# A change to a kernel

A Trainium2 kernel in Tile. Each change is traced through the code before it is run; then its result is given, and at the end why.

## The reference

~~~python
import math
import jax, jax.numpy as jnp
from jax import lax
import numpy as np
D_MODEL = 1024
BATCH = 1
SEQ = 2048
DEPTH = 1
D_MIX = D_MODEL
GLA_WIDTH = D_MIX // 2
GLA_HEADS = 4
GLA_DK = GLA_WIDTH // 2 // GLA_HEADS
GLA_DV = GLA_WIDTH // GLA_HEADS
GLA_RANK = 16
GLA_TAU = 16.0
GLA_CHUNK = 64
DSA_WIDTH = D_MIX - GLA_WIDTH
DSA_HEADS = 8
DSA_DH = DSA_WIDTH // DSA_HEADS
DSA_PATTERN = ((128, 1), (512, 4), (2048, 16))
DSA_BLOCK = 128
REL_BUCKETS = 32
REL_MAX_DIST = 2048
D_FF = 4 * D_MODEL
EPS = 1e-6
NEG = -1e30
IN_SPLITS = (
    GLA_HEADS * GLA_DK,
    GLA_HEADS * GLA_DK,
    GLA_WIDTH,
    GLA_WIDTH,
    GLA_RANK,
    DSA_WIDTH,
    DSA_WIDTH,
    DSA_WIDTH,
)
D_IN = sum(IN_SPLITS)
kernel_name = "hymba_gla_dilated_swa_block"
def rmsnorm(x, g):
    xf = x.astype(jnp.float32)
    y = xf * lax.rsqrt(jnp.mean(xf * xf, axis=-1, keepdims=True) + EPS)
    return (y * g.astype(jnp.float32)).astype(x.dtype)
def t5_bucket(dist):
    max_exact = REL_BUCKETS // 2
    n = np.maximum(dist, 0)
    large = max_exact + (np.log(np.maximum(n, 1) / max_exact)
                         / math.log(REL_MAX_DIST / max_exact)
                         * (REL_BUCKETS - max_exact)).astype(np.int32)
    large = np.minimum(large, REL_BUCKETS - 1)
    return np.where(n < max_exact, n, large).astype(np.int32)
def gla_mixer(q, k, v, glog):
    B, S, H, dk = q.shape
    dv = v.shape[-1]
    C = GLA_CHUNK
    n = S // C
    f32 = jnp.float32
    q = (q.astype(f32) * dk ** -0.5).reshape(B, n, C, H, dk)
    k = k.astype(f32).reshape(B, n, C, H, dk)
    v = v.astype(f32).reshape(B, n, C, H, dv)
    b = jnp.cumsum(glog.astype(f32).reshape(B, n, C, H, dk), axis=2)
    b_last = b[:, :, -1]
    q_dec = q * jnp.exp(b)
    k_inv = k * jnp.exp(-b)
    k_end = k * jnp.exp(b_last[:, :, None] - b)
    causal = jnp.tril(jnp.ones((C, C), dtype=bool))
    att = jnp.einsum('bnihk,bnjhk->bnhij', q_dec, k_inv)
    att = jnp.where(causal, att, 0.0)
    o_intra = jnp.einsum('bnhij,bnjhv->bnihv', att, v)
    inc = jnp.einsum('bnjhk,bnjhv->bnhkv', k_end, v)
    def step(state, inp):
        decay, upd = inp
        return decay[..., None] * state + upd, state
    _, s_prev = lax.scan(step, jnp.zeros((B, H, dk, dv), f32),
                         (jnp.exp(b_last).swapaxes(0, 1), inc.swapaxes(0, 1)))
    s_prev = s_prev.swapaxes(0, 1)
    o_inter = jnp.einsum('bnihk,bnhkv->bnihv', q_dec, s_prev)
    return (o_intra + o_inter).reshape(B, S, H, dv)
def dilated_branch(q, k, v, rel_bias, window, dilation):
    B, S, H, Dh = q.shape
    L = DSA_BLOCK
    span = window // dilation
    unit = dilation * L
    Sp = -(-S // unit) * unit
    n = Sp // dilation
    nb = n // L
    f32 = jnp.float32
    def to_sub(t):
        t = jnp.pad(t, ((0, 0), (0, Sp - S), (0, 0), (0, 0)))
        return t.reshape(B, n, dilation, H, Dh).transpose(0, 2, 3, 1, 4)
    def band(t):
        tb = jnp.pad(t, ((0, 0), (0, 0), (0, 0), (L, 0), (0, 0))).reshape(B, dilation, H, nb + 1, L, Dh)
        return jnp.concatenate([tb[:, :, :, :-1], tb[:, :, :, 1:]], axis=4)
    qb = to_sub(q).reshape(B, dilation, H, nb, L, Dh)
    kb = band(to_sub(k))
    vb = band(to_sub(v))
    steps = L + np.arange(L)[:, None] - np.arange(2 * L)[None, :]
    in_band = (steps >= 0) & (steps <= span)
    key_idx = np.arange(nb)[:, None, None] * L + np.arange(2 * L)[None, None, :] - L
    mask = jnp.asarray(in_band[None] & (key_idx >= 0))
    bias = jnp.transpose(rel_bias[t5_bucket(steps * dilation)], (2, 0, 1)).astype(f32)
    s = jnp.einsum('bdhcqe,bdhcke->bdhcqk', qb, kb).astype(f32) + bias[:, None]
    s = jnp.where(mask, s, NEG)
    m = jnp.max(s, axis=-1, keepdims=True)
    p = jnp.exp(s - m)
    den = jnp.sum(p, axis=-1, keepdims=True)
    o = jnp.einsum('bdhcqk,bdhcke->bdhcqe', p, vb.astype(f32)) / den
    lse = (m + jnp.log(den))[..., 0]
    o = o.reshape(B, dilation, H, n, Dh).transpose(0, 3, 1, 2, 4).reshape(B, Sp, H, Dh)[:, :S]
    lse = lse.reshape(B, dilation, H, n).transpose(0, 3, 1, 2).reshape(B, Sp, H)[:, :S]
    return o, lse
def dilated_mixer(q, k, v, rel_bias):
    q = q * DSA_DH ** -0.5
    outs, lses = [], []
    for window, dilation in DSA_PATTERN:
        o, lse = dilated_branch(q, k, v, rel_bias, window, dilation)
        outs.append(o)
        lses.append(lse)
    w = jax.nn.softmax(jnp.stack(lses, axis=0), axis=0)
    return jnp.sum(w[..., None] * jnp.stack(outs, axis=0), axis=0)
def setup_inputs(seed: int = 0) -> dict:
    key = jax.random.key(seed)
    ks = jax.random.split(key, 16)
    f32 = jnp.float32
    nrm = lambda k, shape, scale: jax.random.normal(k, shape, f32) * scale
    return {
        "x": jax.random.normal(ks[0], (BATCH, SEQ, D_MODEL), f32),
        "attn_norm_g": 1.0 + nrm(ks[1], (DEPTH, D_MODEL), 0.02),
        "w_in": nrm(ks[2], (DEPTH, D_MODEL, D_IN), D_MODEL ** -0.5),
        "gla_gate_w2": nrm(ks[3], (DEPTH, GLA_RANK, GLA_HEADS * GLA_DK), GLA_RANK ** -0.5),
        "gla_gate_b": nrm(ks[4], (DEPTH, GLA_HEADS * GLA_DK), 0.1),
        "gla_norm_g": 1.0 + nrm(ks[5], (DEPTH, GLA_WIDTH), 0.02),
        "rel_bias": nrm(ks[6], (REL_BUCKETS, DSA_HEADS), 0.1),
        "w_out": nrm(ks[7], (DEPTH, D_MIX, D_MODEL), D_MIX ** -0.5),
        "mlp_norm_g": 1.0 + nrm(ks[8], (DEPTH, D_MODEL), 0.02),
        "w_ff1": nrm(ks[9], (DEPTH, D_MODEL, D_FF), D_MODEL ** -0.5),
        "w_ff2": nrm(ks[10], (DEPTH, D_FF, D_MODEL), D_FF ** -0.5),
        "final_norm_g": 1.0 + nrm(ks[11], (D_MODEL,), 0.02),
    }
def reference(x, attn_norm_g, w_in, gla_gate_w2, gla_gate_b, gla_norm_g, rel_bias,
              w_out, mlp_norm_g, w_ff1, w_ff2, final_norm_g):
    B, S, _ = x.shape
    split_at = [int(i) for i in np.cumsum(IN_SPLITS)[:-1]]
    h = x
    for l in range(DEPTH):
        nx = rmsnorm(h, attn_norm_g[l])
        proj = jnp.einsum('bsd,dp->bsp', nx, w_in[l])
        gq, gk, gv, gr, glow, dq, dk_, dv_ = jnp.split(proj, split_at, axis=-1)
        gate_pre = (jnp.einsum('bsr,rk->bsk', glow, gla_gate_w2[l]) + gla_gate_b[l]).astype(jnp.float32)
        glog = jax.nn.log_sigmoid(gate_pre) / GLA_TAU
        o_a = gla_mixer(gq.reshape(B, S, GLA_HEADS, GLA_DK),
                        gk.reshape(B, S, GLA_HEADS, GLA_DK),
                        gv.reshape(B, S, GLA_HEADS, GLA_DV),
                        glog.reshape(B, S, GLA_HEADS, GLA_DK))
        o_a = o_a * lax.rsqrt(jnp.mean(o_a * o_a, axis=-1, keepdims=True) + EPS)
        o_a = o_a * gla_norm_g[l].astype(jnp.float32).reshape(GLA_HEADS, GLA_DV)
        o_a = o_a.reshape(B, S, GLA_WIDTH) * jax.nn.silu(gr.astype(jnp.float32))
        o_b = dilated_mixer(dq.reshape(B, S, DSA_HEADS, DSA_DH),
                            dk_.reshape(B, S, DSA_HEADS, DSA_DH),
                            dv_.reshape(B, S, DSA_HEADS, DSA_DH),
                            rel_bias).reshape(B, S, DSA_WIDTH)
        mixed = jnp.concatenate([o_a, o_b], axis=-1).astype(h.dtype)
        h = h + jnp.einsum('bsm,md->bsd', mixed, w_out[l])
        nm = rmsnorm(h, mlp_norm_g[l])
        a = jnp.square(jax.nn.relu(jnp.einsum('bsd,df->bsf', nm, w_ff1[l])))
        h = h + jnp.einsum('bsf,fd->bsd', a, w_ff2[l])
    return rmsnorm(h, final_norm_g)
_drawn_inputs = setup_inputs
def setup_inputs(seed=0):
    import zlib
    import numpy as np
    out = dict(_drawn_inputs(seed))
    spreads = {}
    factors = {'attn_norm_g': 2.97,
     'gla_gate_b': 3.05,
     'gla_norm_g': 6.558,
     'rel_bias': 6.869,
     'mlp_norm_g': 10.689,
     'final_norm_g': 7.989}
    for name, (base, spread) in spreads.items():
        noise = np.random.default_rng([zlib.crc32(name.encode()), seed]).standard_normal(out[name].shape)
        drawn = base * np.exp(spread * noise) if base else spread * noise
        out[name] = __import__('jax').numpy.asarray(drawn.astype(out[name].dtype))
    for name, factor in factors.items():
        out[name] = (out[name] * factor).astype(out[name].dtype)
    return out
~~~

## The kernel

This version passes the check below. Parts that the changes do not touch are left out, as marked.

~~~python
import math
from contextlib import ExitStack
import numpy as np
import concourse.bass as bass
import concourse.tile as tile
from concourse import mybir
from concourse.masks import make_identity
F32 = mybir.dt.float32
FR = mybir.dt.float32r
I32 = mybir.dt.int32
AF = mybir.ActivationFunctionType
OP = mybir.AluOpType
AX = mybir.AxisListType
S = 2048
D = 1024
NT = S // 128
HT = NT // 2
CH = D // 128
FF = 4096
EPS = 1e-6
BIG = 3e38
NEG = 1e30
GQ, GK, GV, GR, DQ, DK, DV = 0, 256, 512, 1024, 1552, 2064, 2576
DIL = (1, 4, 16)
SLOT = 2112
W1AT = 12
AHEAD, LAG = 3, 2
OTHER = [7, 9, 10, 11, 12, 13] + [14 * k + n for k in (1, 2, 3) for n in (0, 6, 10, 11, 12, 13)]
G0, GE = 8, 56
RELOAD = (10, 11, 12)
BANKS = {"a": 2, "c": 3, "d": 2, "o": 1}
def emit(tc, a, stop=99):
    nc = tc.nc
    V, A, G, T, SP = nc.vector, nc.scalar, nc.gpsimd, nc.tensor, nc.sync
    es = ExitStack()
    const = es.enter_context(tc.tile_pool(name="const", bufs=1))
    up = es.enter_context(tc.tile_pool(name="up", bufs=1))
    psum = es.enter_context(tc.tile_pool(name="psum", bufs=1, space=bass.MemoryType.PSUM))
    dram = es.enter_context(tc.tile_pool(name="dram", bufs=1, space=bass.MemoryType.DRAM))
    def ps(tag):
        return psum.tile([128, 512], F32, name="ps_" + tag, tag=tag, bufs=BANKS[tag])
    def slot(name, dt=F32, n=SLOT):
        return up.tile([128, SLOT], dt, name=name, tag="u", bufs=25)[:, :n]
    def view(t, shape):
        n = int(np.prod(shape))
        names = "abcd"[:len(shape)]
        return t[:, :n].rearrange(f"p ({' '.join(names)}) -> p {' '.join(names)}", **dict(zip(names, shape)))
    def bcast_row(ap, n):
        return bass.AP(tensor=ap.tensor, offset=ap.offset, ap=[[0, 128], [1, n]])
    def mm3(out, sh, sl, mh, ml, first, last):
        T.matmul(out, sh, mh, start=first, stop=False)
        T.matmul(out, sl, mh, start=False, stop=False)
        T.matmul(out, sh, ml, start=False, stop=last)
    def token_rows(ap, c, row, width=D):
        return bass.AP(tensor=ap.tensor, offset=ap.offset + c * 128 * row,
                       ap=[[row, 16], [16 * row, 8], [1, width]])
    A.preload_act_table_set("natural_log_exp_and_others")
    ident = const.tile([128, 128], F32, name="ident")
    make_identity(nc, ident)
    perm = const.tile([128, 128], F32, name="perm")
# ... lines 61 to 63 left out
    eps = const.tile([128, 1], F32, name="eps")
    V.memset(eps, EPS)
    stats = const.tile([128, 48], F32, name="stats")
    stat_at = [0]
    def stat(n=1):
        if stat_at[0] + n > 48:
            stat_at[0] = 0
        s = stats[:, stat_at[0]:stat_at[0] + n]
        stat_at[0] += n
        return s
    def rstd_of(ssq, width, n=1, bias=eps):
        r = stat(n)
        A.activation(r, ssq, AF.Ln, bias=bias, scale=1.0 / width)
        A.activation(r, r, AF.Exp, scale=-0.5)
        return r
    def normed(src, dst, g):
        ss = stat()
        A.activation(dst, src, AF.Square, accum_out=ss)
        r = rstd_of(ss, D)
        V.scalar_tensor_tensor(dst, src, r, g, op0=OP.mult, op1=OP.mult)
    def split_transposed(src, dst, tags="cd"):
        for q in range(2):
            pv = view(ps(tags[q]), (4, 128))
            for k in range(4):
                T.transpose(pv[:, k, :], src[:, (4 * q + k) * 128:(4 * q + k + 1) * 128], ident)
            oh, ol = dst(q)
            A.activation(oh, pv, AF.Copy)
            V.tensor_tensor(ol, pv, oh.bitcast(F32), op=OP.subtract)
    def T_slots(name, n):
        return [[[view(slot(f"{name}{b}{q}{i}", FR), (4, 512)) for i in range(2)] for q in range(2)] for b in range(n)]
    def T_of(m, t):
        return lambda q: [m[t // 4][q][i][:, :, t % 4 * 128:t % 4 * 128 + 128] for i in range(2)]
    def T_at(m, c, b, cols=slice(0, 512)):
        return [m[b][c // 4][i][:, c % 4, cols] for i in range(2)]
    def log_sigmoid(e, p):
        A.activation(e, p, AF.Abs)
        A.activation(e, e, AF.Exp, scale=-1.0)
        A.activation(e, e, AF.Ln, bias=1.0)
        V.scalar_tensor_tensor(e, p, 0.0, e, op0=OP.min, op1=OP.subtract)
    gqD = dram.tile([2, 128, S], F32, name="gqD")
    gkD = dram.tile([2, 128, S], F32, name="gkD")
    gvD = dram.tile([S, 512], F32, name="gvD")
    srD = dram.tile([S, 512], F32, name="srD")
    glD = dram.tile([S, 256], F32, name="glD")
    qD = [dram.tile([128, 2, S], F32, name=f"qD{p}") for p in range(4)]
    kD = [dram.tile([128, 2, S], F32, name=f"kD{p}") for p in range(4)]
    vD = dram.tile([S, 512], F32, name="vD")
    vN = dram.tile([S, 512], F32, name="vN")
    boD = [[dram.tile([S, 132], F32, name=f"boD{p}_{b}") for b in range(2)] for p in range(4)]
    mixD = dram.tile([S, D], F32, name="mixD")
    hD = dram.tile([S, D], F32, name="hD")
    hTD = dram.tile([2, 7, 128, 4, 512], F32, name="hTD")
    actD = dram.tile([7, 2, FF // 256, 128, 512], F32, name="actD")
    tD = dram.tile([2, FF // 256, 128, 512], F32, name="tD")
    rowD = dram.tile([8, 3, 384], F32, name="rowD")
    rbD = [dram.tile([8, 128, 384], F32, name=f"rbD{d}") for d in range(3)]
# ... lines 120 to 123 left out
    GP = 1056
# ... lines 125 to 128 left out
    def stage():
        stg_at[0] = (stg_at[0] + 1) % 4
        return stg_ring[:, stg_at[0]]
    groups = [("dv", DV, 256), ("gr", GR, 264), ("dq", DQ, 128), ("dk", DK, 128), ("dq", DQ + 256, 128),
              ("dk", DK + 256, 128), ("gq", GQ, 128), ("gk", GK, 128), ("gv", GV, 256)]
    NG = len(groups)
# ... lines 135 to 140 left out
    TF = {j: [slot(f"tb{j}", FR) for _ in range(2 if j < 7 else 1)] for j in order}
    xt = slot("xt")
    TB = {j: [view(t, (4, 512)) for t in TF[j]] for j in order}
    xs = [t[:, D * q:D * q + D] for t in (xp, bp) for q in range(2)] + [c21[:, :D], last[:, :D]]
    xs += [xt[:, D * q:D * q + D] for q in range(2)]
    nTD = dram.tile([7, 128, 4, 512], F32, name="nTD")
    def load_w(g, n, k):
        if g < 2 * NG:
            _, c0, w = groups[g % NG]
            SP.dma_start(raws[n][:, k, :, :w], w_in[:, 4 * k:4 * k + 4, c0 + n * w:c0 + n * w + w])
    def comb(at, w):
        t = view(combs[at % 3], (2, 4, max(w, 256)))
        return [t[:, q, :, :w] for q in range(2)]
# ... lines 154 to 181 left out
    def gate(glow, t):
        gT = gTs[t % 2]
        V.memset(gT, 1.0)
        pt = ps("d")
        T.transpose(pt[:16, :128], glow, ident)
        V.tensor_copy(gT[:16], pt[:16, :128])
        pg = ps("d")[:, :256]
        T.matmul(pg, gT, w2b, start=True, stop=True)
        e = stage()[:, :256]
        log_sigmoid(e, pg)
        SP.dma_start(glD[t * 128:t * 128 + 128], e)
    def outputs(g):
        return (c11, (c12, c22)[g % 2], c21, (c22, c12)[g % 2])
# ... lines 195 to 231 left out
    def product(at, i):
# ... lines 233 to 236 left out
        B, W = TB[j], comb(at, w)
# ... lines 238 to 277 left out
    def bias_rows():
        rb, oh, rbo = xp[:33, :8], view(xp[:33, 8:], (3, 384)), view(bp[:8], (3, 384))
        SP.dma_start(rb[:32], a["rel_bias"])
        V.memset(rb[32:33], NEG)
        V.tensor_scalar(rb[:32], rb[:32], -1.0, None, op0=OP.mult)
        SP.dma_start(oh, a["c_onehot"])
        for d in range(3):
            p = ps("o")
            T.matmul(p[:8, :384], rb, oh[:, d], start=True, stop=True)
            V.tensor_copy(rbo[:, d], p[:8, :384])
        SP.dma_start(rowD, rbo)
    def spread_bias(d, h):
        row = rowD[h:, d]
        tc.keep_in_program_order(
            SP.dma_start(rbD[d][h:h + 2].rearrange("h p n -> p h n"),
                         bass.AP(tensor=row.tensor, offset=row.offset, ap=[[0, 128], [3 * 384, 2], [1, 384]])))
    def split(hi, lo, src):
        A.activation(hi, src, AF.Copy)
        V.tensor_tensor(lo, src, hi.bitcast(F32), op=OP.subtract)
    def x_load(t, dst):
        SP.dma_start(dst, x2[t * 128:t * 128 + 128])
    X = {}
    def x_stat(t):
        ss = stat()
        A.activation(TF[4][0][:, :D], xs[t], AF.Square, accum_out=ss)
        X[t] = rstd_of(ss, D)
    def x_scale(t):
        for cs in (slice(0, 512), slice(512, D)) if t == 0 else (slice(0, D),):
            V.scalar_tensor_tensor(xs[t][:, cs], xs[t][:, cs], X[t], gB[:, cs], op0=OP.mult, op1=OP.mult)
    def transposed(xt, last=None, pin=False, by=ident):
        out = []
        for q in range(2):
            pv = view(ps("cd"[q]), (4, 128))
            for k in range(4):
                of = xt[:, (4 * q + k) * 128:(4 * q + k + 1) * 128]
                ins = T.transpose(pv[:, k, :], last if last is not None and 4 * q + k == 7 else of, by)
                if pin and q + k == 0:
                    tc.keep_in_program_order(ins)
            out.append(pv)
        return out
    def parts(j, i):
        return [v[:, :, i * 128:i * 128 + 128] for v in TB[j]]
    def kept(t, pv):
        for q in range(2):
            A.activation(view(xs[t][:, 512 * q:], (4, 128)), pv[q], AF.Copy)
# ... lines 323 to 335 left out
    def sixth_sum(i):
        b21, t2 = [view(xs[k][:, 512:], (4, 128)) for k in (i, i + 4)]
        V.tensor_tensor(b21, b21, t2, op=OP.subtract)
        split(*parts(4, i), b21)
    def last_sums(i):
        b11, t2 = view(xs[i], (4, 128)), view(xs[i + 4][:, 512:], (4, 128))
        V.tensor_tensor(b11, t2, b11, op=OP.subtract)
        if i == 3:
            TF[7].append(slot("tb7", FR))
            TB[7].append(view(TF[7][1], (4, 512)))
# ... lines 346 to 373 left out
    def pin(ins, h):
        if h == 0:
            tc.keep_in_program_order(ins)
    def load_head(h):
        pr, hh = divmod(h, 2)
        t = pairs[h] = [slot("qs", FR, S)]
        pin(SP.dma_start(t[0].bitcast(F32), qD[pr][64 * hh:64 * hh + 64].rearrange("r d s -> (r d) s")), h)
        yield
        for part in range(2):
            t.append(slot(f"k{part + 1}", FR, S))
            rows = kD[pr][64 * hh:64 * hh + 64, part]
            pin(SP.dma_start(t[-1].bitcast(F32), bass.AP(tensor=rows.tensor, offset=rows.offset,
                                                         ap=[[2 * S, 64], [0, 2], [1, S]])), h)
            yield
    def reload(n):
        j, cs = order[n // 2], slice(1024 * (n % 2), 1024 * (n % 2) + 1024)
        t = (xp, bp)[n // 2 % 2][:, cs]
        SP.dma_start(t, nTD[j - 1].rearrange("p c s -> p (c s)")[:, cs])
        def rest():
            hi, lo = [v[:, cs] for v in TF[j]]
            tc.keep_in_program_order(A.activation(hi, t, AF.Copy))
            V.tensor_tensor(lo, t, hi.bitcast(F32), op=OP.subtract)
            if n + 4 < 14:
                back.append(reload(n + 4))
        return rest
# ... lines 399 to 422 left out
        def turned(t):
            return transposed(xs[t], by=perm)
# ... lines 425 to 464 left out
        for at in (0, 1):
# ... lines 466 to 483 left out
        for at in (2, 3, 4):
# ... lines 485 to 500 left out
    for at in range(5, len(jobs)):
# ... lines 502 to 504 left out
        if at in (7 * NG - 7, 7 * NG - 6):
# ... lines 506 to 511 left out
        if at in OTHER:
# ... lines 513 to 515 left out
        if at in (len(jobs) - 13, len(jobs) - 10, len(jobs) - 9):
# ... lines 517 to 524 left out
    def load_v(pr, br, later=lambda n, f, *args: f(*args)):
# ... lines 526 to 537 left out
        return vt
    nb = [None, None, None]
    def load_bias(d):
        n = 256 if d < 2 else 128
# ... lines 542 to 557 left out
    def pack_q(h, br, part):
        if part == 0:
            packed[h, br] = slot("qp", FR, S)
        src, dst = pairs[h][0], packed[h, br]
        if br == 1:
            dst = dst[:, 512 * part:512 * part + 512].rearrange("e (r i) -> e i r", r=4)
            src = src[:, 512 * part:512 * part + 512].rearrange("e (i r) -> e i r", r=4)
        else:
            dst = dst.rearrange("e (r i) -> e r i", r=16)[:, 4 * part:4 * part + 4]
            src = src.rearrange("e (i r) -> e r i", r=16)[:, 4 * part:4 * part + 4]
        G.tensor_copy(dst, src)
    def windows(br, n):
        step = (1, 4, 1)[br]
        if br == 2:
            return (n, [0]) if n < 15 else (n - 1, [1])
        return (n, [0]) if n < step else (n - step, [0, 1])
    def k_cols(t, br, first):
        if br == 0:
            return t[:, 128 * first:128 * first + 256]
        if br == 1:
            b, r = divmod(first, 4)
            return t.rearrange("p (x r i) -> p r x i", r=4, i=8)[:, r, 16 * b:16 * b + 32, :]
        return t.rearrange("p (x r i) -> p r x i", r=16, i=8)[:, first:first + 2]
    turn = [0]
    ring = {}
    def work(name):
        i = ring.get(name, 0)
        ring[name] = (i + 1) % 4
        return ring[name + "s"][:, i]
    class Unit:
        def __init__(self, b, ns):
            self.b, self.ns = b, ns
            self.blocks = []
        def scores(self):
# ... lines 592 to 594 left out
            O = self.b.O
            pe = work("pe")
            each = 2 if br < 2 else 1
            for at in range(0, len(self.ns), 2):
                sp = ps("c")
                rest = []
                for e, n in enumerate(self.ns[at:at + 2]):
                    first, used = windows(br, n)
                    q, s = qs[:, 128 * n:128 * n + 128], sp[:, 256 * e:256 * e + 256]
                    T.matmul(s, q, k_cols(k1, br, first), start=True, stop=False)
                    yield
                    T.matmul(s, q, k_cols(k2, br, first), start=False, stop=True)
                    w = 128 * len(used)
                    s = s[:, 128 * used[0]:128 * used[0] + w]
                    p = pe[:, 128 * each * (at + e):128 * each * (at + e) + w]
                    rest.append((n, s, p, w, used, first))
                    if e == 0:
                        yield
                for n, s, p, w, used, first in rest:
                    bias = nb[br][:, h, :] if w == 256 or br == 2 else nb[br][:, h, 128:]
                    nm = O[:, n, 130 + h % 2:131 + h % 2]
                    V.tensor_tensor_reduce(p, s, bias, scale=1.0, scalar=BIG, op0=OP.add, op1=OP.min, accum_out=nm)
                    A.activation(p, p, AF.Exp, bias=nm, scale=-1.0)
                    for i, u in enumerate(used):
                        self.blocks.append((p[:, 128 * i:128 * i + 128], n,
                                            first + ((1, 4, 1)[br] if br < 2 else 1) * u, u == used[0], u == used[-1]))
                yield
        def transpose(self):
# ... lines 623 to 635 left out
        def values(self):
            hh = self.b.h % 2
            cols = slice(hh * 65, hh * 65 + 65)
            for i, (_, n, blk, first, last) in enumerate(self.blocks):
                if n % 4 == 0 and first:
                    self.b.opsum = view(ps("a"), (4, 65))
                T.matmul(self.b.opsum[:, n % 4], self.pt[:, i * 128:i * 128 + 128], self.b.v[:, blk, cols],
                         start=first, stop=last)
                if n % 4 == 3 and last:
                    V.tensor_copy(self.b.O[:, n - 3:n + 1, cols], self.b.opsum)
                yield
    class Branch:
        pass
    def store_branch(pr, br, O, half=1):
        dst = boD[pr][br - 1]
        if br == 1:
            bs = slice(2 * half, 2 * half + 2)
            issue_later(2 - half, dst.rearrange("(b p r) n -> p b (r n)", b=4, r=4)[:, bs],
                        O.rearrange("p (b r) n -> p b (r n)", b=4)[:, bs])
        else:
            issue_later(3, dst.rearrange("(p r) n -> p (r n)", r=16), O.rearrange("p r n -> p (r n)"))
    small = const.tile([128, 96], F32, name="small")
    def combine_load(pr, half):
        ts, u = slice(8 * half, 8 * half + 8), slot("cmb")
        R = [view(u[:, 1056 * b:], (8, 132)) for b in range(2)]
        for b in range(2):
            SP.dma_start(R[b], boD[pr][b].rearrange("(t p) n -> p t n", p=128)[:, ts])
        return R
    def combine(pr, t0, n, loaded, X):
        ts = slice(t0, t0 + n)
        R = [outs[pr, 0][:, ts], *[r[:, t0 % 8:t0 % 8 + n] for r in loaded]]
        at = (small if t0 < 8 else gst["small"])[:, t0 // 4 % 2 * 48 if n == 4 else 0:]
        E, Z, M = view(at, (3, n, 2)), view(at[:, 6 * n:], (2, n, 2)), view(at[:, 10 * n:], (n, 2))
        nm = [r[:, :, 130:132] for r in R]
        den = [r[:, :, 0:130:129] for r in R]
        W = X if pr == 3 else G
# ... lines 672 to 682 left out
        if pr < 3:
            yield
        tc.keep_in_program_order(V.reciprocal(Z[:, 1], Z[:, 0]))
        for b in range(3):
            W.tensor_tensor(E[:, b], E[:, b], Z[:, 1], op=OP.mult)
        yield
        for t in range(0, n, 4):
            rs = [r[:, t:t + 4, 1:129].rearrange("p t (h e) -> p t h e", h=2) for r in R]
            for b, r in enumerate(rs):
                wb = E[:, b, t:t + 4].unsqueeze(3).to_broadcast([128, 4, 2, 64])
                X.tensor_tensor(r, r, wb, op=OP.mult)
                if b:
                    X.tensor_tensor(rs[0], rs[0], r, op=OP.add)
                    yield
        if pr < 3 or t0 >= 8:
            issue_later(3 if pr < 3 else 2,
                        mixD[:, 512 + 128 * pr:640 + 128 * pr].rearrange("(t p) n -> p t n", p=128)[:, ts],
                        R[0][:, :, 1:129])
    due, clock = [], [0]
    def issue_later(n, *args):
        due.append((clock[0] + n, args))
    def issue(now):
        clock[0] = now
        for x in [x for x in due if x[0] <= now]:
            due.remove(x)
            SP.dma_start(*x[1])
    gst = {}
    def gla_start():
        ua, ub, uc, ud = [slot("gla") for _ in range(4)]
        gst["AT"] = view(ua, (4, 128))
        gst["SS"] = view(ua[:, 512:], (2, 128))
        gst["eq"] = [view(ua[:, 768 + 512 * i:], (2, 2, 128)) for i in range(2)]
        G.memset(ua[:, :1792], 0.0)
        cm = ua[:, 1792:1920].bitcast(I32)
        SP.dma_start(cm, a["c_causal"])
        gst["cm"] = cm
        gst["rT"] = ua[:, 1920:2050]
        SP.dma_start(gst["rT"], a["c_cum"])
        gst["w"] = [ua[:, 2050 + 2 * i:2052 + 2 * i] for i in range(2)]
        gst["ss"] = [ua[:, 2056 + 4 * i:2060 + 4 * i] for i in range(2)]
        gst["ep"] = [view(ub[:, 260 * i:], (2, 130)) for i in range(2)]
        gst["em"] = [view(ub[:, 520 + 256 * i:], (2, 128)) for i in range(2)]
        gst["kn"] = view(ub[:, 1032:], (2, 128))
        gst["g"] = [ub[:, 1288 + 256 * i:1544 + 256 * i] for i in range(2)]
        gst["sq"] = ub[:, 1800:1928]
        gst["small"] = ub[:, 1928:2024]
        gst["gq"] = [view(uc[:, 256 * i:], (2, 128)) for i in range(2)]
        gst["gk"] = [view(uc[:, 512 + 256 * i:], (2, 128)) for i in range(2)]
        gst["gv"] = [uc[:, 1024 + 512 * i:1536 + 512 * i] for i in range(2)]
        gst["sr"] = [ud[:, 512 * i:512 * i + 512] for i in range(2)]
        gst["o"] = [view(ud[:, 1024 + 512 * i:], (4, 128)) for i in range(2)]
        gla_load(0)
        gla_load_v(0)
        gla_load(1)
    def gla_load(t):
        if t < NT:
            tk = slice(t * 128, t * 128 + 128)
            SP.dma_start(gst["g"][t % 2], glD[tk])
            SP.dma_start(gst["gq"][t % 2], gqD.rearrange("j p s -> p j s")[:, :, tk])
            SP.dma_start(gst["gk"][t % 2], gkD.rearrange("j p s -> p j s")[:, :, tk])
    def gla_load_v(t):
        if t < NT:
            tk = slice(t * 128, t * 128 + 128)
            SP.dma_start(gst["gv"][t % 2], gvD[tk])
            SP.dma_start(gst["sr"][t % 2], srD[tk])
    def gla_decay(t):
        g, ep, em = gst["g"][t % 2], gst["ep"][t % 2], gst["em"][t % 2]
        pb = view(ps("o"), (2, 256))
        for j in range(2):
            T.matmul(pb[:, j, :130], g[:, j * 128:j * 128 + 128], gst["rT"], start=True, stop=True)
        A.activation(ep, pb[:, :, :130], AF.Exp)
        A.activation(em, pb[:, :, :128], AF.Exp, scale=-1.0)
        G.tensor_tensor(em, em, gst["gk"][t % 2], op=OP.mult)
        for s in range(2):
            r = slice(64 * s, 64 * s + 64)
            G.tensor_tensor(gst["eq"][t % 2][r, :, s], ep[r, :, :128], gst["gq"][t % 2][r], op=OP.mult)
        if t:
            G.tensor_tensor(gst["w"][t % 2], gst["ep"][1 - t % 2][:, :, 129], ep[:, :, 128], op=OP.mult)
    def gla_scores(t):
        em, pa = gst["em"][t % 2], view(ps("o"), (4, 128))
        for j in range(2):
            T.matmul(pa[:, 2 * j:2 * j + 2], em[:, j], gst["eq"][t % 2][:, j], start=True, stop=True)
        V.copy_predicated(gst["AT"], gst["cm"][:, None, :].to_broadcast([128, 4, 128]), pa)
    def gla_steps():
        gla_decay(0)
        yield
        gla_scores(0)
        yield
        for t in range(NT):
            more = t + 1 < NT
            if more:
                gla_decay(t + 1)
                yield
            st, at, eq, em = gst["SS"], gst["AT"], gst["eq"][t % 2], gst["em"][t % 2]
            gv, sr, o, ss = gst["gv"][t % 2], gst["sr"][t % 2], gst["o"][t % 2], gst["ss"][t % 2]
            po = view(ps("o"), (2, 256))
            for j in range(2):
                for s in range(2):
                    h, oh = 2 * j + s, po[:, j, s * 128:s * 128 + 128]
                    T.matmul(oh, eq[:, j, s], st[:, j], start=True, stop=False)
                    T.matmul(oh, at[:, h], gv[:, h * 128:h * 128 + 128], start=False, stop=True)
            A.activation(o.rearrange("p (j s) e -> p j (s e)", s=2), po, AF.Copy)
            for h in range(4):
                A.activation(gst["sq"], o[:, h], AF.Square, accum_out=ss[:, h:h + 1])
            yield
            if more:
                kn = gst["kn"]
                pk = view(ps("o"), (2, 128))
                for j in range(2):
                    T.transpose(pk[:, j], em[:, j], ident)
                A.activation(kn, pk, AF.Copy)
                gla_load(t + 2)
                gla_load_v(t + 1)
                yield
                gla_scores(t + 1)
            rr = rstd_of(ss, 128, 4)
            G.tensor_tensor(o, o, view(sr, (4, 128)), op=OP.mult)
            for h in range(4):
                A.activation(o[:, h], o[:, h], AF.Copy, scale=rr[:, h:h + 1])
            issue_later(6, token_rows(mixD, t, D, width=512), o.rearrange("p h e -> p (h e)"))
            yield
            if more:
                pi, w = view(ps("o"), (2, 256)), gst["w"][1 - t % 2]
                for j in range(2):
                    T.matmul(pi[:, j], kn[:, j], gv[:, j * 256:j * 256 + 256], start=True, stop=True)
                for s in range(2):
                    r = slice(64 * s, 64 * s + 64)
                    V.tensor_tensor(st[r], st[r], pi[r, :, s * 128:s * 128 + 128], op=OP.add)
                for j in range(2):
                    A.activation(st[:, j], st[:, j], AF.Copy, scale=w[:, j:j + 1])
                yield
    wo = a["w_out"].rearrange("o (c p) n -> p (o c) n", p=128)
    WO = []
    def load_wo(n):
        for c in range(len(WO), len(WO) + n):
            raw = slot("woraw")[:, :D]
            w = view(slot("wo", FR), (2, D))
            SP.dma_start(raw, wo[:, c])
            A.activation(w[:, 0], raw, AF.Copy)
            V.tensor_tensor(w[:, 1], raw, w[:, 0].bitcast(F32), op=OP.subtract)
            WO.append(w)
    list(heads)
    for part in range(4):
        pack_q(0, 2, part)
    ring["pes"], ring["pts"] = view(slot("pe"), (4, 512)), view(slot("pt"), (4, 512))
    vs = {}
    for d in (2, 1, 0):
        load_bias(d)
        vs[0, d] = load_v(0, d)
        if d == 2:
            gla_start()
    def alternate(*streams):
        streams = list(streams)
        while streams:
            for x in list(streams):
                if next(x, streams) is streams:
                    streams.remove(x)
    def before(b):
        pr, hh = divmod(b.h, 2)
        if (pr, b.br) not in outs:
            outs[pr, b.br] = view(slot(f"O{b.br}"), (NT, 132))
        b.head, b.O = pairs[b.h], outs[pr, b.br]
    def after(b):
        pr, hh = divmod(b.h, 2)
        if hh and b.br:
            store_branch(pr, b.br, b.O)
        if hh and pr < 3:
            vs[pr + 1, b.br] = load_v(pr + 1, b.br, lambda n, *f: at_unit(clock[0] + AHEAD + 1 + 2 * n, *f))
    units = []
    plan = {}
    def at_unit(n, *f):
        plan.setdefault(n, []).append(f)
    got, running = {}, {}
    def combine_at(pr, t0, n, at, steps):
        if at is not None:
            at_unit(at + AHEAD, lambda: got.update({(pr, t0 // 8): combine_load(pr, t0 // 8)}))
        def step():
            if (pr, t0) not in running:
                running[pr, t0] = combine(pr, t0, n, got[pr, t0 // 8], V if pr == 3 and t0 % 8 else G)
            next(running[pr, t0], None)
        for k in steps:
            at_unit(k + AHEAD, step)
    for pr in range(4):
        seq = [(hh, br) for hh in range(2) for br in (2, 1, 0)]
        if pr == 3:
            seq = [(0, 2), (0, 1), (1, 2), (1, 1), (0, 0), (1, 0)]
        for hh, br in seq:
            b = Branch()
            b.h, b.br = 2 * pr + hh, br
            m = 4 if br == 2 else 2
            first = len(units)
            if br:
                for part in range(4) if first else ():
                    at_unit(first - 4 + part, pack_q, b.h, br, part)
            if br == 2 and first:
                pieces = load_head(b.h)
                for n in (13, 11, 8):
                    at_unit(first - n, lambda p: next(p), pieces)
                if hh == 0:
                    for half in range(2):
                        combine_at(pr - 1, 8 * half, 8, first - 2 + 7 * half, [first + 4 + 7 * half + n for n in range(8)])
            if (pr, br) != (3, 0):
                for n in range(0, NT, m):
                    units.append(Unit(b, range(n, n + m)))
            elif hh:
                for n in range(0, NT, 4):
                    for w in (was, b):
                        units.extend(Unit(w, range(n + k, n + k + 2)) for k in (0, 2))
                for n, at in ((0, 8), (4, 11), (8, 14), (12, 18)):
                    combine_at(3, n, 4, first + 5 + n // 8 if n % 8 == 0 else None, [first + at + k for k in range(4)])
            was = b
    NU = len(units)
    for i in range(8):
        at_unit(NU - 28 + 3 * i + AHEAD, load_wo, 1)
    gla = gla_steps()
    for k in range(-AHEAD, NU + LAG):
        tr, pv, sc = iter(()), iter(()), iter(())
        if 0 <= k < NU:
            tr = units[k].transpose()
        if 0 <= k - LAG:
            u = units[k - LAG]
            u.b.v = vs[u.b.h // 2, u.b.br]
            pv = u.values()
        if k + AHEAD < NU:
            u = units[k + AHEAD]
            if u.ns[0] == 0:
                before(u.b)
            sc = u.scores()
        issue(k)
        for f, *args in plan.get(k + AHEAD, ()):
            f(*args)
        alternate(pv, sc, tr)
        if k >= G0 and (k - G0) * GE // 100 > (k - G0 - 1) * GE // 100:
            next(gla, None)
        if 0 <= k - LAG:
            u = units[k - LAG]
            if u.ns[-1] == NT - 1:
                after(u.b)
            elif u.ns[-1] == HT - 1 and u.b.h % 2 and u.b.br == 1:
                store_branch(u.b.h // 2, 1, u.b.O, 0)
    for _ in gla:
        pass
    for k in range(NU + LAG + AHEAD, max(plan) + 1):
        for f, *args in plan.get(k, ()):
            f(*args)
    issue(NU + 99)
    if stop <= 2:
        es.close()
        return
    gs = slot("gs")
    gM, gF = gs[:, :D], gs[:, D:2 * D]
    bb, tb = slot("bb"), slot("tb")
    rb, TF, TB = [slot("rb")], {}, {}
    def norm_to_T(src, dst, t):
        normed(src, dst, gM)
        half, i = t // HT, t % 4
        b = [view(bb[:, 512 * q:], (4, 128)) for q in range(4)]
        k = t % HT // 4
        for q, pv in enumerate(transposed(dst)):
            A.activation(b[2 * k + q], pv, AF.Copy)
        if k == 0:
            return
        (b11, b21, b12, b22), (t2, t4, t3) = b, [view(tb[:, 512 * q:], (4, 128)) for q in range(3)]
        V.tensor_tensor(b12, b12, b11, op=OP.subtract)
        V.tensor_tensor(t2, b22, b12, op=OP.subtract)
        V.tensor_tensor(t4, b21, t2, op=OP.subtract)
        V.tensor_tensor(t3, t2, b11, op=OP.subtract)
        for j, v in ((1, b11), (2, b21), (5, b12), (6, t2), (3, b22), (4, t4), (7, t3)):
            SP.dma_start(hTD[half, j - 1][:, :, i * 128:i * 128 + 128], v)
    turns = [0]
    def reload(j, half, t=None):
        if t is None:
            t = rb[turns[0] % len(rb)]
            turns[0] += 1
        SP.dma_start(t[:, :2048], hTD[half, j - 1].rearrange("p c s -> p (c s)"))
        def rest():
            if j not in TF:
                TF[j] = [slot(f"hb{j}", FR) for _ in range(2)]
                TB[j] = [view(v, (4, 512)) for v in TF[j]]
            for cs in (slice(0, 1024), slice(1024, 2048)):
                split(*[v[:, cs] for v in TF[j]], t[:, cs])
                yield
        return rest()
    def mix_T(t):
        u = view(slot("mx"), (2, D))
        to = D - 128 if t < 8 else D
        for cs in (slice(0, 512), slice(512, to)) if t in (0, 4) else (slice(0, to),):
            SP.dma_start(u[:, 0, cs], mixD[t * 128:t * 128 + 128, cs])
        if t not in tiles[:2]:
            SP.dma_start(u[:, 1], x2[t * 128:t * 128 + 128])
        m = view(slot("mT", FR), (2, CH, 128))
        for q, pv in enumerate(transposed(u[:, 0], outs[3, 0][:, t, 1:129] if t < 8 else None)):
            split(*[m[:, i, 4 * q:4 * q + 4] for i in range(2)], pv)
        return u, m
    w1 = a["w_ff1"].rearrange("o (c p) n -> p (o c) n", p=128)
    NP = FF // 256
    jobs1 = [(g, j) for g in range(2 * NP) for j in order]
    raw1, combs1, acc1 = [], [], []
    def load_w1(g):
        if g < 2 * NP:
            if len(raw1) < 2:
                raw1.append(view(slot("w1raw"), (CH, 256)))
            g0 = g % NP * 256
            SP.dma_start(raw1[g % 2], w1[:, :, g0:g0 + 256])
    def prep1(at):
        if at >= len(jobs1):
            return
        g, j = jobs1[at]
        if not combs1:
            combs1.extend(view(c[:, 1024 * q:], (2, 4, 128)) for c in [slot("w1comb", FR) for _ in range(2)]
                          for q in range(2))
        r = raw1[g % 2]
        (a11, a12), (a21, a22) = [[r[:, 4 * k:4 * k + 4, n * 128:n * 128 + 128] for k in range(2)] for n in range(2)]
        c = combs1[at % 4]
        split(c[:, 0], c[:, 1], {1: a11, 2: a12, 5: a21, 6: a21, 3: a12, 4: a22, 7: a21}[j])
        if j == 2:
            V.tensor_tensor(a21, a21, a22, op=OP.add)
        if j == 5:
            V.tensor_tensor(a21, a21, a11, op=OP.subtract)
            V.tensor_tensor(a12, a12, a21, op=OP.subtract)
        if j == 6:
            V.tensor_tensor(a21, a22, a21, op=OP.subtract)
        if j == 7:
            load_w1(g + 2)
    tags = list("acdcadco")
    def bank():
        tags.append(tags.pop(0))
        return ps(tags[-1])
    def product1(at):
        g, j = jobs1[at]
        half, gh = divmod(g, NP)
        if not acc1:
            acc = [slot("acc1") for _ in range(4)]
            acc1.extend(t[:, 512 * q:512 * q + 512] for t in acc for q in range(4))
        X, c11, c12, c21, c22, s2, s4 = acc1[7 * (g % 2):7 * (g % 2) + 7]
        p = bank()
        B, W = TB[j], combs1[at % 4]
        for c in range(4):
            mm3(p, W[:, 0, c], W[:, 1, c], B[0][:, c], B[1][:, c], c == 0, c == 3)
        def square(v):
            A.activation(v, v, AF.Relu)
            A.activation(v, v, AF.Square)
        def store(q, n, v):
            q.dma_start(actD[n - 1, half, gh], v)
        if j in (1, 5, 4):
            A.activation({1: X, 5: c22, 4: c21}[j], p, AF.Copy)
        elif j == 2:
            V.tensor_tensor(c11, p, X, op=OP.add)
            square(c11)
            store(A, 1, c11)
        elif j == 6:
            V.tensor_tensor(X, p, X, op=OP.add)
            V.tensor_tensor(c12, X, c22, op=OP.add)
        elif j == 3:
            V.tensor_tensor(c12, p, c12, op=OP.add)
            square(c12)
        else:
            V.tensor_tensor(X, p, X, op=OP.add)
            V.tensor_tensor(c21, c21, X, op=OP.add)
            V.tensor_tensor(c22, c22, X, op=OP.add)
            square(c22)
            square(c21)
            store(SP, 4, c22)
            store(SP, 2, c21)
            V.tensor_tensor(X, c12, c22, op=OP.add)
            V.tensor_tensor(s2, X, c11, op=OP.subtract)
            V.tensor_tensor(c12, c11, c12, op=OP.subtract)
            V.tensor_tensor(s4, c21, s2, op=OP.subtract)
            for n, v in ((5, X), (6, s2), (7, c12), (3, s4)):
                store(SP, n, v)
    tiles = [8 * half + i + 4 * k for half in range(2) for i in range(4) for k in range(2)]
    nxt = mix_T(tiles[0])
    late = None
    back = []
    for at, t in enumerate(tiles):
        u, m = nxt
        if at + 1 < NT:
            nxt = mix_T(tiles[at + 1])
        if at == 0:
            for v, k in ((u, t), (nxt[0], tiles[1])):
                tc.keep_in_program_order(SP.dma_start(v[:, 1], x2[k * 128:k * 128 + 128]))
            tc.keep_in_program_order(SP.dma_start(gM, bcast_row(a["mlp_norm_g"], D)))
        h = u[:, 1]
        p = [ps("a"), ps("a")]
        parts_ = 2 if at < 2 else 1
        for q in range(parts_):
            for n in range(2):
                cs = slice(n * 512, n * 512 + 512)
                for c in range(q * CH // parts_, (q + 1) * CH // parts_):
                    mm3(p[n], m[:, 0, c], m[:, 1, c], WO[c][:, 0, cs], WO[c][:, 1, cs], c == 0, c == CH - 1)
                if q == parts_ - 1:
                    V.tensor_tensor(h[:, cs], p[n], u[:, 1, cs], op=OP.add)
        SP.dma_start(hD[t * 128:t * 128 + 128], h)
        if late is not None:
            norm_to_T(*late)
        if back:
            list(back.pop())
        if at in RELOAD:
            back.append(reload(order[at - RELOAD[0]], 0))
        if at == W1AT:
            load_w1(0)
        if at == W1AT + 1:
            prep1(0)
            prep1(1)
        late = (h, u[:, 0], t)
    w2 = a["w_ff2"].rearrange("o (c p) n -> p (o c) n", p=128)
    out2 = a["out"].rearrange("o s d -> (o s) d")
    order2 = (1, 2, 5, 6, 3, 4, 7)
    phases = [(j, half) for j in order2 for half in range(2)]
    raw_a, comb_a, raw_b, comb_b, sums = [], [], [], [], {}
    def load_a(n):
        if n < 4 * len(phases):
            j, half = phases[n // 4]
            if len(raw_a) < 2:
                raw_a.append(view(slot("ra"), (4, 512)))
            SP.dma_start(raw_a[n % 2], actD[j - 1, half, 4 * (n % 4):4 * (n % 4) + 4].rearrange("c p s -> p c s"))
    def prep_a(n):
        if n >= 8 * len(phases):
            return
        if len(comb_a) < 3:
            comb_a.append(view(slot("ca", FR), (2, 2, 512)))
        c = comb_a[n % 3]
        split(c[:, 0], c[:, 1], raw_a[n // 2 % 2][:, n % 2 * 2:n % 2 * 2 + 2])
        if n % 2:
            load_a(n // 2 + 2)
    def load_b(n):
        if n >= 56:
            return
        j, c = order2[n // 8], 2 * (n % 8)
        if len(raw_b) < 2:
            raw_b.append(view(slot("rb2"), (2, 2, 512)))
        pairs2 = tD.rearrange("k c p s -> k p c s")
        of = {(k, m): w2[:, 2 * c + k:2 * c + k + 3:2, 512 * m:512 * m + 512] for k in range(2) for m in range(2)}
        kept = [pairs2[k][:, c:c + 2] for k in range(2)]
        for at, v in enumerate({1: [of[0, 0]], 2: [of[1, 0]], 5: [of[0, 1], of[0, 0]], 6: [of[1, 1], kept[0]],
                                3: [of[1, 1]], 4: [of[1, 0], kept[1]], 7: [of[1, 1], of[0, 1]]}[j]):
            SP.dma_start(raw_b[n % 2][:, at], v)
    def prep_b(n):
# ... lines 1121 to 1131 left out
        load_b(n + 2)
    def load_h(v, half, t, n):
        rows = hD[1024 * half + 512 * t:1024 * half + 512 * t + 512, 512 * n:512 * n + 512]
        SP.dma_start(v, rows.rearrange("(i p) n -> p i n", p=128))
    def output(C, half, t, i, last=False):
        scr = sums["scr"][:, 512 * (i % 4):512 * (i % 4) + 512]
        ss, part = stat(2), stat()
# ... lines 1139 to 1145 left out
        A.activation(C[0], C[0], AF.Copy, scale=r)
        row = 1024 * half + 512 * t + i * 128
        SP.dma_start(out2[row:row + 128, 512:], C[1])
        (A if last else SP).dma_start(out2[row:row + 128, :512], C[0])
    def taken(ph, i, p):
        j, half = phases[ph]
        R = sums.setdefault(half, {})
        if j == 1 and i == 0:
            R["X"] = view(slot("sumX"), (4, 512))
            for name, t, n in (("a", 0, 0), ("b", 0, 1), ("d", 1, 1)):
                R[name] = view(slot("sum" + name), (4, 512))
                load_h(R[name], half, t, n)
        if "scr" not in sums:
            sums["scr"] = slot("scr")
        X, ca, cb, cd = [R[k][:, i] for k in "Xabd"]
        def add(x, y):
            V.tensor_tensor(x, x, y, op=OP.add)
# ... lines 1163 to 1174 left out
        elif j == 3:
            add(cb, p)
            output([ca, cb], half, 0, i)
            if i == 3:
                load_h(R["a"], half, 1, 0)
        elif j == 4:
            add(ca, p)
            add(ca, X)
        else:
            add(ca, p)
            add(cd, p)
            output([ca, cd], half, 1, i, ph == len(phases) - 1 and i == 3)
    def mm2(p, n, c, i):
        l, r = comb_a[n % 3], comb_b[n % 8]
        tk = slice(i * 128, i * 128 + 128)
        mm3(p, l[:, 0, c, tk], l[:, 1, c, tk], r[:, 0, c], r[:, 1, c], n % 8 == 0 and c == 0, n % 8 == 7 and c == 1)
# ... lines 1191 to 1194 left out
    for at in range(7):
# ... lines 1196 to 1202 left out
        product1(at)
    first, parts_at = 7 * (NP - 1), {}
    for n in range(14):
        parts_at.setdefault(first + 1 + n * 4 // 5, []).append(n // 2)
    halves, begun = {}, set()
    for at in range(7, len(jobs1)):
        if at == first - 2:
            halves.update({n: reload(order[n], 1) for n in range(2)})
        prep1(at + 2)
# ... lines 1212 to 1221 left out
        if at in (len(jobs1) - 4, len(jobs1) - 2):
# ... lines 1223 to 1225 left out
    BAT = {1: 0, 2: 1, 4: 2, 5: 3, 7: 4, 9: 5, 10: 6, 12: 7}
    left = None
    for ph, (j, half) in enumerate(phases):
        P = [bank() for _ in range(4)]
        for k in range(8):
            n = 8 * ph + k
            prep_a(n + 2)
            at = k + 8 * (1 - half)
            if ph == 0:
                if k < 6:
                    prep_b(k + 2)
            elif at in BAT:
                prep_b(8 * (ph // 2 + half) + BAT[at])
            if left and k < 4:
                taken(ph - 1, k, left[k])
# ... lines 1241 to 1251 left out
def _order():
    r, i = np.divmod(np.arange(128), 8)
    return 16 * i + r
def _buckets(dist):
    n = np.maximum(dist, 0)
    large = 16 + (np.log(np.maximum(n, 1) / 16) / math.log(2048 / 16) * 16).astype(np.int32)
    return np.where(n < 16, n, np.minimum(large, 31)).astype(np.int32)
def _constants():
# ... lines 1260 to 1265 left out
    cum = np.zeros((128, 130), np.float32)
    first = (o < 64).astype(np.float32)
    cum[:, :128] = (o[:, None] <= o[None, :]).astype(np.float32) - first[:, None]
    cum[:, 128] = first
    cum[:, 129] = 1.0 - first
    causal = (o[:, None] <= o[None, :]).astype(np.int32)
    return {"c_onehot": onehot, "c_cum": cum / 16.0, "c_causal": causal}
_INS = ["x", "attn_norm_g", "w_in", "gla_gate_w2", "gla_gate_b", "gla_norm_g", "rel_bias", "w_out",
        "mlp_norm_g", "w_ff1", "w_ff2", "final_norm_g"]
def build(nc, inputs, stop=99):
    arrays, aps = {}, {}
    for name in _INS:
        arrays[name] = np.ascontiguousarray(inputs[name])
    arrays.update(_constants())
    for name, v in arrays.items():
        aps[name] = nc.dram_tensor(name, v.shape, mybir.dt.from_np(v.dtype), kind="ExternalInput").ap()
    aps["out"] = nc.dram_tensor("out", (1, S, D), F32, kind="ExternalOutput").ap()
    with tile.TileContext(nc, schedule_with_timeline_sim=True) as tc:
        emit(tc, aps, stop)
    return arrays
def kernel(**inputs):
    import concourse.bacc as bacc
    from concourse.bass_utils import run_bass_kernel_spmd
    nc = bacc.Bacc("TRN2", target_bir_lowering=False, num_devices=1)
    arrays = build(nc, inputs)
    r = run_bass_kernel_spmd(nc, [arrays], core_ids=[0])
    return r.results[0]["out"]
~~~

## The check

Each version is built for the chip and then run in the instruction-level simulator with its race detector on. The run must end, and the outputs must be finite and agree with the reference within bounds. A version can fail by a data race, a semaphore race, a deadlock, NaN or inf, wrong values, a read of memory that it has not written, or a refusal by the build. The simulator fills memory that was never written with NaN and refuses most reads of bytes that still belong to an earlier tile. Tile gives a tile its slot at its first write; tiles of one tag take their slots in the order in which the code first writes them, while other ready work may be reordered; a deadlock over slots is found when the kernel is built.

## Change 1, to the kernel above

~~~diff
--- before.py
+++ after.py
@@ -880,7 +880,8 @@
                     at_unit(first - n, lambda p: next(p), pieces)
                 if hh == 0:
                     for half in range(2):
-                        combine_at(pr - 1, 8 * half, 8, first - 2 + 7 * half, [first + 4 + 7 * half + n for n in range(8)])
+                        combine_at(pr - 1, 8 * half, 8, first - 2 + 8 * half,
+                                   [first + 4 + 9 * half + n for n in (0, 1, 2, 3, 5, 6, 8, 9)])
             if (pr, br) != (3, 0):
                 for n in range(0, NT, m):
                     units.append(Unit(b, range(n, n + m)))
@@ -889,7 +890,7 @@
                     for w in (was, b):
                         units.extend(Unit(w, range(n + k, n + k + 2)) for k in (0, 2))
                 for n, at in ((0, 8), (4, 11), (8, 14), (12, 18)):
-                    combine_at(3, n, 4, first + 5 + n // 8 if n % 8 == 0 else None, [first + at + k for k in range(4)])
+                    combine_at(3, n, 4, first + 5 + n // 8 * 5 if n % 8 == 0 else None, [first + at + k for k in range(4)])
             was = b
     NU = len(units)
     for i in range(8):
~~~

### Trace

1. The diff, hunk by hunk.
   - Hunk 1 (pairs 0 to 2, combined during the next pair): the half-1 `cmb` load moves from `first - 2 + 7` to `first - 2 + 8`. Half-0 steps become first+4,5,6,7,9,10,12,13. Half-1 steps become first+13,14,15,16,18,19,21,22. Tag "u" (25 slots), `small`, `gst["small"]`, `outs[pr, 0]`, `boD`, `mixD`.
   - Hunk 2 (pair 3): the half-1 load moves from first+6 to first+10. The half-0 load stays at first+5.

2. Clock. `at_unit(k + AHEAD, ...)` runs when `k + AHEAD` equals the plan index, so p = step+3. Unit p is scored at p, transposed at p-3 and its values run at p-5. A pair has 4+8+8+4+8+8 = 40 units; NU=160. With p relative to a pair's first unit, loads are at 1 and 9 (before: 1 and 8). Half 0 steps at 7,8,9,10,12,13,15,16; half 1 at 16,17,18,19,21,22,24,25.

3. Does every generator still finish? For pr<3, n=8, the printed part yields once at `if pr < 3`, once after Z and four times in the t loop, so seven `next` calls reach the store. Lines 672 to 682 of `combine` are left out. The lists still hold eight entries, as before, so the same code runs. `next(..., None)` tolerates a spare call.

4. Is `got` filled before its read? Half 1 is loaded at 9 and first used at 16. In pair 3, `first` is 24 relative: half 1 is loaded at 24+10+3=37 and `combine(3, 8, ...)` starts at 24+14+3=41. `combine(3, 12, ...)` starts at 24+18+3=45. The key exists each time.

5. Are the DRAM bytes there? Branch 1 of the old pair ends its values at p=-4 and is stored one clock later, before the load at 1. In pair 3, unit 23 has its values at 28 and the store goes at 29, before loads at 32 and 37. `boD` is per pair and not rewritten.

6. Both halves now meet at p=16, half 0's last call and half 1's first. Half 0 uses `small`, half 1 `gst["small"]`, by `t0 < 8`. E, Z and M end at 48, 80 and 96 columns, inside each. The next user of either region is a pair later (pair 3: 35 and 41), after 16 and 25. Their `outs[pr, 0]` rows, 0-7 and 8-15, are disjoint.

7. Can longer lives exhaust "u" in pairs 1 and 2? At p=12: pe and pt 2, gla 4, bias at most 3 (`load_bias` is left out), v 3, O 4 with the old O0, two heads 6, cmb 2: 24. The older schedule reached this too. Half 0's cmb now lasts to 13 or 15. At 16, cmb is 1 and the packed q adds 1, so 24. At 20 the old head's three go. The old O0 leaves at its store, 27 or 28; there the sum is lower.

8. Pair 3 is tighter, since head 7 loads at -1, 1 and 4. At p=9: 12 + O 3 + heads 6 + packed 2 + cmb 2 = 25, exactly full. At 12 `packed[7, 1]` arrives after `packed[6, 1]` had its last score at 11: 25 again.

9. `load_wo` starts at NU-28+3, relative 15, and wants two slots. Does it close a cycle? Half 0's cmb is last read by 15, `packed[7, 2]` and `nb[2]` by unit 15's scores. None of those readers needs a tile first written later. The pinned `V.reciprocal(Z[:, 1], Z[:, 0])` of half 1 moves from 15/16 to 17/18, possibly behind this weight split. Holding cmb half 1 and old O0 throughout gives 9+3+3+6+1+1 = 23, plus woraw and wo = 25, even keeping bias 2. It fits.

10. Later wo tiles: at 18, `nb[2]` is gone, 22+1+2 = 25. At 21, v2 left after values at 20. At 24, O2 (store 23), `packed[7, 1]` and `nb[1]` are gone. At 28, old O0 leaves by its store; that store needs no later tile. The pair 3 half-1 cmb is now first written after wo at 36, which lowers pressure at 33; by then the gla steps are done (79 steps at 56 per 100 from k=8).

11. Late stores: pair 2's half 1 issues by 28, before `mix_T` reads `mixD`. Pair 3's remain under `issue(NU + 99)`. Engines are unchanged: the combine of pairs 0 to 2 stays on G, whose operands are SBUF only.

12. Weighing: no data order changes, only lifetimes. The riskiest new access is the half-1 `cmb` and old O0 held to 24-28 in pair 3 while `load_wo` takes slots. It closes on readers that need no later tile, by `for n in (0, 1, 2, 3, 5, 6, 8, 9)` ending at 25. A slot deadlock is the residual risk; the forecast is a pass.

Verdict before the run: it passes the check (chance of passing: 86 in 100).

### Result

The version passed the check. It also gave the right result on a Trainium2 chip.

## Why change 1 passed

A near version produced NaN or inf:

~~~text
NonfiniteError: mixD_103 has 49152 nan elements, 100%
~~~

From that version to this one:

~~~diff
--- before.py
+++ after.py
@@ -882,5 +882,5 @@
                     for half in range(2):
                         combine_at(pr - 1, 8 * half, 8, first - 2 + 8 * half,
-                                   [first + 4 + 9 * half + n for n in (0, 1, 2, 3, 5, 6, 8)])
+                                   [first + 4 + 9 * half + n for n in (0, 1, 2, 3, 5, 6, 8, 9)])
             if (pr, br) != (3, 0):
                 for n in range(0, NT, m):
~~~

The fragile place is the number of `next` calls each `combine` generator gets. Its store into `mixD` comes after the last yield, and `next(running[pr, t0], None)` reports nothing if the generator is left short. The passing list `(0, 1, 2, 3, 5, 6, 8, 9)` spreads the calls out but keeps eight, as `range(8)` had.

The near version made seven. The printed part of `combine` has six yields for pr < 3 and n = 8, so seven calls would do. The failure implies a further yield among the lines left out. The eighth call therefore queues `issue_later(3 if pr < 3 else 2, ...)`.

Its absence fits the message: `mix_T(0)` reads `slice(512, to)` with `to = D - 128`, which is 128 rows by 384 columns, or 49152 elements. Those are the mixed columns of pairs 0 to 2, none stored, hence 100% NaN. Naming this read is likely, since the message gives only the tensor and the count.

The rule comes from the code and the message: every generator whose store comes after its last yield must be advanced past that yield. In this version the pair 2 store is issued at relative 28, long before `mixD` is read.

The trace in hindsight. Step 3 decided it, by "The lists still hold eight entries", though its count rested on left-out lines. Two readings there are false: "seven `next` calls reach the store" should be eight, and the eighth is thus no "spare call". Step 2's "transposed at p-3 and its values run at p-5" is false as worded: unit p is transposed at p+3 and its values run at p+5, which is what steps 5 and 10 in fact use. Step 7's "27 or 28" for the release of old O0 is 28: the eighth call is at 25, and `issue_later(3` adds three. Steps 7 to 10 also lean on the unseen `load_bias` and `load_v` for slot counts. The build went through, which settles their open doubt about a slot deadlock.

To carry over. When a change respaces the calls that drive a generator through `next(..., None)`, count the calls against every yield before its final store, and treat a count made with body lines left out as a lower bound.
